# A change to a kernel

A Trainium2 kernel in Tile for eight cores. Each change is traced through the code before it is run; then its result is given, and at the end why.

## The inputs

From the reference program:

~~~python
D_MODEL = 1024
BATCH = 1
SEQ = 512
DEPTH = 1
DEC_BATCH = 1
DEC_SEQ = 512
PAST_LEN = 128
GRID_W = 64
QBLK = 128
D_PLE = 256
EPS = 1e-6
H_A = 4
DH_A = 64
W_A = H_A * 2 * DH_A
H_B = 8
KV_B = 2
REP_B = H_B // KV_B
DH_B = 64
W_B = H_B * DH_B
ROPE_THETA = 10000.0
H_C = 8
DH_C = 64
W_C = H_C * DH_C
NA_ROWS = 8
NA_COLS = 16
T5_BUCKETS = 32
T5_MAX_DIST = 128
IN_SIZES = (
    2 * H_A * DH_A, 2 * H_A * DH_A, W_A, W_A,
    W_B, KV_B * DH_B, KV_B * DH_B, W_B,
    W_C, W_C, W_C, W_C,
    3 * D_MODEL,
)
IN_W = sum(IN_SIZES)
kernel_name = "hybrid_diff_gqa_natten_encoder"
_drawn_inputs = setup_float32
def setup_float32(seed: int = 0) -> dict:
    key = jax.random.key(0)
    ks = jax.random.split(key, 20)
    f32 = jnp.float32
    def nrm(k, shape, scale):
        return jax.random.normal(k, shape, f32) * scale
    return {
        "x_prompt": nrm(ks[0], (BATCH, SEQ, D_MODEL), 1.0),
        "x_sample": nrm(ks[1], (DEC_BATCH, DEC_SEQ, D_MODEL), 1.0),
        "p_prompt": nrm(ks[2], (DEPTH, BATCH, SEQ, D_PLE), 1.0),
        "p_sample": nrm(ks[3], (DEPTH, DEC_BATCH, DEC_SEQ, D_PLE), 1.0),
        "t5_table": nrm(ks[4], (T5_BUCKETS, 2 * H_A), 0.2),
        "pre_norm_g": 1.0 + nrm(ks[5], (DEPTH, D_MODEL), 0.1),
        "w_in": nrm(ks[6], (DEPTH, D_MODEL, IN_W), D_MODEL ** -0.5),
        "lambda_qk": nrm(ks[7], (DEPTH, 4, DH_A), 0.1),
        "subln_g": 1.0 + nrm(ks[8], (DEPTH, 2 * DH_A), 0.1),
        "q_norm_g": 1.0 + nrm(ks[9], (DEPTH, DH_B), 0.1),
        "k_norm_g": 1.0 + nrm(ks[10], (DEPTH, DH_B), 0.1),
        "na_rpb": nrm(ks[11], (DEPTH, H_C, 2 * NA_ROWS - 1, 2 * NA_COLS - 1), 0.2),
        "w_branch_a": nrm(ks[12], (DEPTH, W_A, D_MODEL), W_A ** -0.5),
        "w_branch_b": nrm(ks[13], (DEPTH, W_B, D_MODEL), W_B ** -0.5),
        "w_branch_c": nrm(ks[14], (DEPTH, W_C, D_MODEL), W_C ** -0.5),
        "w_out": nrm(ks[15], (DEPTH, D_MODEL, D_MODEL), D_MODEL ** -0.5),
        "post_norm_g": 1.0 + nrm(ks[16], (DEPTH, D_MODEL), 0.1),
        "w_ple_proj": nrm(ks[17], (DEPTH, D_PLE, D_MODEL), D_PLE ** -0.5),
        "w_ple_gate": nrm(ks[18], (DEPTH, D_MODEL, D_MODEL), D_MODEL ** -0.5),
    }
def setup_float32(seed=0):
    import zlib
    import numpy as np
    out = dict(_drawn_inputs(seed))
    spreads = {}
    factors = {'q_norm_g': 8.0, 'k_norm_g': 8.0, 'na_rpb': 3.795}
    for name, (base, spread) in spreads.items():
        noise = np.random.default_rng([zlib.crc32(name.encode()), seed]).standard_normal(out[name].shape)
        drawn = base * np.exp(spread * noise) if base else spread * noise
        out[name] = __import__('jax').numpy.asarray(drawn.astype(out[name].dtype))
    for name, factor in factors.items():
        out[name] = (out[name] * factor).astype(out[name].dtype)
    return out
def setup_inputs():
    return {k: jnp.asarray(v).astype(jnp.bfloat16) for k, v in setup_float32(0).items()}
~~~

## The kernel

This version passes the check below.

~~~python
import math
import numpy as np
import concourse.bass as bass
from concourse import mybir
BF = mybir.dt.bfloat16
F32 = mybir.dt.float32
ACTF = mybir.ActivationFunctionType
ALU = mybir.AluOpType
AX = mybir.AxisListType
GROUPS = [list(range(8))]
EPS = 1e-6
NEG = -1e30
def input_shard_spec():
    return {}
def _t5_onehot():
    rel = np.arange(-511, 512)
    nb, max_exact = 16, 8
    ret = np.where(rel > 0, nb, 0)
    n = np.abs(rel)
    nf = np.maximum(n, 1).astype(np.float32)
    large = max_exact + (
        np.log(nf / np.float32(max_exact)) / np.float32(math.log(128 / max_exact)) * np.float32(nb - max_exact)
    ).astype(np.int32)
    large = np.minimum(large, nb - 1)
    bucket = ret + np.where(n < max_exact, n, large)
    oh = np.zeros((32, 1024), np.float32)
    oh[bucket, np.arange(1023)] = 1.0
    return oh
def _rope():
    t = np.arange(512)
    row, col = (t // 64).astype(np.float32), (t % 64).astype(np.float32)
    inv = np.float32(10000.0) ** (-np.arange(16, dtype=np.float32) / np.float32(16))
    ang = np.stack([row[:, None] * inv, col[:, None] * inv], axis=1)
    ang = np.stack([ang, ang], axis=2)
    cos, sin = np.cos(ang), np.sin(ang).copy()
    sin[:, :, 0, :] *= -1.0
    return cos.reshape(512, 64), sin.reshape(512, 64)
def _np_bf16(a):
    return np.asarray(a).astype(mybir.dt.np(BF))
def kernel(tc, ins, outs):
    nc = tc.nc
    xp, xs = ins["x_prompt"], ins["x_sample"]
    w_in = ins["w_in"]
    pid = nc.partition_id()
    s = pid % 2
    j = pid // 2
    kvg = pid // 4
    ident_d = nc.inline_tensor(_np_bf16(np.eye(128)), name="c_ident")
    oh_d = nc.inline_tensor(_np_bf16(_t5_onehot()), name="c_onehot")
    cos, sin = _rope()
    rope_np = np.stack([cos, sin], axis=1).reshape(4, 128, 2, 64).transpose(1, 2, 0, 3)
    rope_d = nc.inline_tensor(np.ascontiguousarray(rope_np.astype(np.float32)), name="c_rope")
    qc = np.arange(64)
    sc = np.clip(qc - 8, 0, 48)
    ok = (qc[None, :] >= sc[:, None]) & (qc[None, :] < sc[:, None] + 16)
    cm = np.where(ok, 0.0, NEG)[::-1]
    cmask_d = nc.inline_tensor(_np_bf16(np.concatenate([cm, cm], 0)), name="c_cmask")
    scr_a = nc.dram_tensor("scr_a", [2, 1024], BF)
    scr_c = nc.dram_tensor("scr_c", [2, 576], BF)
    zpad_d = nc.inline_tensor(_np_bf16(np.zeros((2, 48))), name="c_zpad")
    zpad2_d = nc.inline_tensor(_np_bf16(np.zeros((2, 63))), name="c_zpad2")
    with (
        tc.sbuf_pool(name="cst", bufs=1) as cp,
        tc.sbuf_pool(name="wrk", bufs=2) as wk,
        tc.psum_pool(name="ps", bufs=2) as ps,
    ):
        with tc.manual_schedule(engines={mybir.EngineType.SP, mybir.EngineType.Pool}):
            ident = cp.tile([128, 128], BF, name="ident")
            nc.sync.dma_start(out=ident[:], in_=ident_d[:, :])
            xt = cp.tile([128, 4, 1024], BF, name="xt", tag="s0")
            for rb in range(4):
                nc.sync.dma_start(out=xt[:, rb, :], in_=xp[0, rb * 128:(rb + 1) * 128, :], cond=(s == 0))
                nc.sync.dma_start(out=xt[:, rb, :], in_=xs[0, rb * 128:(rb + 1) * 128, :], cond=(s != 0))
            t5t = cp.tile([32, 2], BF, name="t5t")
            oh = cp.tile([32, 1024], BF, name="oh", tag="thg")
            preg = cp.tile([128, 8], BF, name="preg")
            gq = cp.tile([128, 4, 64], BF, name="gq")
            with nc.allow_non_contiguous_dma(reason="small"):
                nc.gpsimd.dma_start(out=t5t[:], in_=ins["t5_table"][:, bass.ds(j * 2, 2)])
                nc.gpsimd.dma_start(out=oh[:], in_=oh_d[:, :])
                nc.sync.dma_start(out=preg[:], in_=ins["pre_norm_g"][0, :].rearrange("(k p) -> p k", p=128))
            nc.gpsimd.dma_start(
                out=scr_c[:, 48:513],
                in_=ins["na_rpb"][0, bass.ds(j * 2, 2), :, :].rearrange("h a b -> h (a b)"),
            )
            nc.gpsimd.dma_start(out=scr_c[:, 0:48], in_=zpad_d[:, :])
            nc.gpsimd.dma_start(out=scr_c[:, 513:576], in_=zpad2_d[:, :])
            def wslice(col, n):
                return w_in[0, :, bass.ds(col, n)].rearrange("(k p) n -> p k n", p=128)
            tcols = [j * 128, 512 + j * 128, 3328 + j * 128, 3840 + j * 128, 1536 + j * 128, 2816 + j * 128, 4864 + j * 128]
            wTall = cp.tile([128, 8, 8, 128], BF, name="wTall", tag="s1")
            wT = [wTall[:, i] for i in range(7)]
            wV = cp.tile([128, 8, 512], BF, name="wV", tag="s2")
            def ldT(i):
                nc.sync.dma_start(out=wT[i], in_=wslice(tcols[i], 128))
            nc.sync.dma_start(out=wV[:, :, 64:128], in_=wslice(2560 + kvg * 64, 64))
            nc.sync.dma_start(out=wV[:, :, 0:64], in_=wslice(2688 + kvg * 64, 64))
            nc.sync.dma_start(out=wV[:, :, 128:256], in_=wslice(2048 + j * 128, 128))
            fb = cp.tile([128, 2, 16, 64], BF, name="fb")
            for a in range(2):
                nc.gpsimd.memset(fb[:, :, 15 * a:15 * a + 1, :], 0.0)
                for h in range(2):
                    nc.gpsimd.dma_start(
                        out=fb[a * 64:(a + 1) * 64, h, a:a + 15, :],
                        in_=bass.AP(scr_c, h * 576, [[1, 64], [31, 15], [1, 64]]),
                    )
            rope = cp.tile([128, 2, 4, 64], F32, name="rope", tag="mT")
            nc.gpsimd.dma_start(out=rope[:], in_=rope_d[:, :, :, :])
            for i, nm in enumerate(["q_norm_g", "k_norm_g"]):
                nc.gpsimd.dma_start(out=gq[:, 2 * i, :], in_=ins[nm][0, :].partition_broadcast(128))
            cmask = cp.tile([128, 64], BF, name="cmask")
            nc.gpsimd.dma_start(out=cmask[:], in_=cmask_d[:, :])
            lam_in = cp.tile([128, 4, 64], BF, name="lam_in")
            nc.gpsimd.dma_start(out=lam_in[:], in_=ins["lambda_qk"][0, :, :].partition_broadcast(128))
            sgc = cp.tile([128, 1], BF, name="sgc")
            with nc.allow_non_contiguous_dma(reason="small"):
                nc.gpsimd.dma_start(out=sgc[:], in_=ins["subln_g"][0, :].unsqueeze(1))
            ldT(0)
            ldT(1)
            relp = [ps.tile([2, 512], F32, name="pj", bufs=2) for _ in range(2)]
            relb = cp.tile([2, 1024], BF, name="relb", tag="mtile")
            for c in range(2):
                nc.tensor.matmul(relp[c][:], lhsT=t5t[:], rhs=oh[:, c * 512:(c + 1) * 512], start=True, stop=True)
                nc.vector.tensor_copy(out=relb[:, c * 512:(c + 1) * 512], in_=relp[c][:])
            nc.sync.dma_start(out=scr_a[:, :], in_=relb[:])
            tz = cp.tile([128, 2, 896], BF, name="tz")
            nc.sync.dma_start(out=tz[:], in_=bass.AP(scr_a, 0, [[1, 128], [1024, 2], [1, 896]]))
            nc.sync.dma_start(out=wV[:, :, 256:384], in_=wslice(1024 + j * 128, 128))
            nc.sync.dma_start(out=wV[:, :, 384:512], in_=wslice(4352 + j * 128, 128))
            for i in (4, 5, 2, 3, 6):
                ldT(i)
            xo = cp.tile([128, 1024], BF, name="xo")
            po = cp.tile([128, 256], BF, name="po")
            for h, (xx, pp) in enumerate([(xp, ins["p_prompt"]), (xs, ins["p_sample"])]):
                nc.sync.dma_start(out=xo[h * 64:(h + 1) * 64, :], in_=xx[0, bass.ds(pid * 64, 64), :])
                nc.sync.dma_start(out=po[h * 64:(h + 1) * 64, :], in_=pp[0, 0, bass.ds(pid * 64, 64), :])
            wg = [cp.tile([128, 8, 512], BF, name=f"wg{c}", tag="s0" if c == 0 else f"wg{c}") for c in range(6)]
            wb = cp.tile([128, 12, 1024], BF, name="wb")
            for c in (1, 2, 3, 4, 5, 0):
                nc.sync.dma_start(
                    out=wg[c][:], in_=w_in[0, :, 5376 + c * 512:5376 + (c + 1) * 512].rearrange("(k p) n -> p k n", p=128)
                )
            for b, nm in enumerate(["w_branch_a", "w_branch_b", "w_branch_c"]):
                nc.sync.dma_start(out=wb[:, 4 * b:4 * b + 4, :], in_=ins[nm][0, :, :].rearrange("(k p) n -> p k n", p=128))
            nhalf = cp.tile([128, 16], F32, name="nhalf")
            nc.vector.memset(nhalf[:], -0.5)
            identf = cp.tile([128, 128], F32, name="identf")
            nc.gpsimd.tensor_copy(out=identf[:], in_=ident[:])
            preg32 = cp.tile([128, 8], F32, name="preg32")
            nc.vector.tensor_copy(out=preg32[:], in_=preg[:])
            v = cp.tile([128, 4, 5, 66], BF, name="v")
            nc.gpsimd.memset(v[:, :, 0:2, 64:66], 1.0)
            nc.gpsimd.memset(v[:, :, 2:5, 64:66], 2.0)
            def rsqrt(out, in_, n):
                nc.gpsimd.tensor_tensor(out=out, in0=in_, in1=nhalf[:, 0:n], op=ALU.pow)
            ssq = cp.tile([128, 8], F32, name="ssq")
            rx = cp.tile([128, 8], F32, name="rx")
            hT = cp.tile([128, 8, 512], BF, name="hT", tag="s3")
            def row_factor(src, i, eng):
                junk = wk.tile([128, 1024], BF, name="junk")
                if eng:
                    nc.scalar.activation(junk[:], src, ACTF.Square, accum_out=ssq[:, i:i + 1])
                else:
                    nc.vector.tensor_tensor_reduce(
                        out=junk[:], in0=src, in1=src, scale=1.0, scalar=0.0, op0=ALU.mult, op1=ALU.add,
                        accum_out=ssq[:, i:i + 1],
                    )
                nc.vector.tensor_scalar(
                    out=ssq[:, i:i + 1], in0=ssq[:, i:i + 1], scalar1=1.0 / 1024, scalar2=EPS, op0=ALU.mult, op1=ALU.add
                )
            flip = [0]
            def evac(out, in_):
                flip[0] ^= 1
                if flip[0]:
                    nc.scalar.copy(out=out, in_=in_)
                else:
                    nc.vector.tensor_copy(out=out, in_=in_)
            def xposed(src, dst, rows, act):
                for kg in range(2):
                    tp = ps.tile([128, 4, 128], BF, name="tp", bufs=2)
                    for k in range(4):
                        nc.tensor.transpose(tp[:, k, :], src[:, (kg * 4 + k) * 128:(kg * 4 + k + 1) * 128], ident[:])
                    if kg and act:
                        for k in range(4):
                            nc.scalar.activation(
                                dst[:, 4 + k, rows], tp[:, k, :], ACTF.Copy, scale=preg32[:, 4 + k:5 + k]
                            )
                    else:
                        nc.vector.tensor_tensor(
                            out=dst[:, kg * 4:kg * 4 + 4, rows], in0=tp[:],
                            in1=preg[:, kg * 4:kg * 4 + 4].unsqueeze(2).to_broadcast([128, 4, 128]), op=ALU.mult,
                        )
            for rb in range(4):
                xposed(xt[:, rb, :], hT, slice(rb * 128, (rb + 1) * 128), rb < 3)
            for rb in range(4):
                row_factor(xt[:, rb, :], rb, rb % 2 == 0)
            rsqrt(rx[:, 0:4], ssq[:, 0:4], 4)
            tabq = cp.tile([128, 2, 4, 2, 64], F32, name="tabq", tag="wpe")
            tabk = cp.tile([128, 2, 4, 64], F32, name="tabk")
            gsw = gq[:].rearrange("p (i c) (a h f) -> p i c a h f", c=2, a=2, h=2)
            for i in range(2):
                for hh in range(2):
                    nc.gpsimd.tensor_copy(out=gsw[:, i, 1, :, hh, :], in_=gsw[:, i, 0, :, 1 - hh, :])
            for c in range(2):
                for h in range(2):
                    nc.vector.scalar_tensor_tensor(
                        out=tabq[:, c, :, h, :], in0=rope[:, c], scalar=0.125,
                        in1=gq[:, c, :].unsqueeze(1).to_broadcast([128, 4, 64]), op0=ALU.mult, op1=ALU.mult,
                    )
                nc.gpsimd.tensor_tensor(
                    out=tabk[:, c], in0=rope[:, c], in1=gq[:, 2 + c, :].unsqueeze(1).to_broadcast([128, 4, 64]), op=ALU.mult
                )
            RB = cp.tile([128, 512], F32, name="RB", tag="x1T")
            rps = ps.tile([128, 512], F32, name="pj", bufs=2)
            for rb in range(4):
                nc.tensor.matmul(rps[:, rb * 128:(rb + 1) * 128], lhsT=rx[:, rb:rb + 1].to_broadcast([128, 128]), rhs=identf[:], start=True, stop=True)
            nc.scalar.copy(out=RB[:], in_=rps[:])
            bqk = cp.tile([128, 4, 192], F32, name="bqk", tag="x1")
            bk, bq = bqk[:, :, 0:64], bqk[:, :, 64:192]
            def token_proj(rb, part):
                p = ps.tile([128, 512], F32, name="pj", bufs=2)
                c = part * 256
                for k in range(8):
                    nc.tensor.matmul(
                        p[:, 0:256], lhsT=hT[:, k, rb * 128:(rb + 1) * 128], rhs=wV[:, k, c:c + 256],
                        start=(k == 0), stop=(k == 7),
                    )
                if part == 0:
                    nc.scalar.activation(bqk[:, rb, :], p[:, 64:256], ACTF.Copy, scale=rx[:, rb:rb + 1])
                    nc.vector.tensor_scalar(
                        out=v[:, rb, 2, 0:64], in0=p[:, 0:64], scalar1=rx[:, rb:rb + 1], scalar2=None, op0=ALU.mult
                    )
                else:
                    pv4 = p[:, 0:256].rearrange("p (g d) -> p g d", d=64)
                    nc.scalar.activation(v[:, rb, 0:2, 0:64], pv4[:, 0:2], ACTF.Copy, scale=rx[:, rb:rb + 1])
                    nc.vector.tensor_scalar(
                        out=v[:, rb, 3:5, 0:64], in0=pv4[:, 2:4], scalar1=rx[:, rb:rb + 1], scalar2=None, op0=ALU.mult
                    )
            def projT(i):
                p = ps.tile([128, 512], F32, name="pj", bufs=2)
                for k in range(8):
                    nc.tensor.matmul(p[:], lhsT=wT[i][:, k, :], rhs=hT[:, k, :], start=(k == 0), stop=(k == 7))
                return p
            def proj_qk(i, scale, name, rev=0):
                p = projT(i)
                t = cp.tile([128, 512], BF, name=name)
                o, a, r = t[:], p[:], RB[:]
                if rev:
                    o, a, r = (z.rearrange("p (a b) -> p a b", b=rev) for z in (o, a, r))
                    o = o[:, :, ::-1]
                nc.vector.scalar_tensor_tensor(out=o, in0=a, scalar=scale, in1=r, op0=ALU.mult, op1=ALU.mult)
                return t
            ysend = [cp.tile([128, 512], BF, name=f"ysend{b}") for b in range(3)]
            yrecv = [cp.tile([128, 8, 64], BF, name=f"yrecv{b}") for b in range(3)]
            gT = [None] * 3
            def gate(b):
                p = projT(4 + b)
                gx = wk.tile([128, 512], BF, name="gx")
                nc.vector.tensor_tensor(out=gx[:], in0=p[:], in1=RB[:], op=ALU.mult)
                th = wk.tile([128, 512], BF, name="th")
                nc.scalar.activation(th[:], gx[:], ACTF.Tanh, scale=0.5)
                g = cp.tile([128, 512], BF, name=f"gT{b}")
                nc.vector.scalar_tensor_tensor(out=g[:], in0=th[:], scalar=1.0, in1=gx[:], op0=ALU.add, op1=ALU.mult)
                if b == 0:
                    nc.vector.tensor_scalar(out=g[:], in0=g[:], scalar1=sg4[:], scalar2=None, op0=ALU.mult)
                gT[b] = g
            def softmax_T(S, bias_ap, scale_ap=None):
                nmx = wk.tile([128, 1], F32, name="nmx", bufs=6)
                P = wk.tile([128, 512], BF, name="P", bufs=3)
                if bias_ap is not None:
                    t = wk.tile([128, 512], F32, name="t", tag="t", bufs=3)
                    nc.vector.tensor_tensor_reduce(
                        out=t[:], in0=S[:], in1=bias_ap, scale=-1.0, scalar=3.0e38, op0=ALU.add, op1=ALU.min,
                        accum_out=nmx[:],
                    )
                    nc.scalar.activation(P[:], t[:], ACTF.Exp, bias=nmx[:], scale=-1.0)
                else:
                    nc.vector.tensor_reduce(out=nmx[:], in_=S[:], axis=AX.X, op=ALU.max, negate=True)
                    nc.scalar.activation(P[:], S[:], ACTF.Exp, bias=nmx[:], scale=1.0)
                tp = ps.tile([128, 4, 128], BF, name="tp", bufs=2)
                for kb in range(4):
                    nc.tensor.transpose(tp[:, kb, :], P[:, kb * 128:(kb + 1) * 128], ident[:])
                PT = wk.tile([128, 4, 128], BF, name="PT", bufs=3)
                nc.vector.tensor_copy(out=PT[:], in_=tp[:])
                return PT
            def pv(PT, v, n):
                o = ps.tile([128, 132], F32, name="o", bufs=2)
                for kb in range(4):
                    nc.tensor.matmul(o[:, 0:n], lhsT=PT[:, kb, :], rhs=v(kb), start=(kb == 0), stop=(kb == 3))
                return o
            def finish(b, qb, yn):
                rev = [128, 128, 64][b]
                def rows(ap):
                    ap = ap.rearrange("p (a r) -> p a r", r=rev)
                    return ap if b == 1 else ap[:, :, ::-1]
                tp = ps.tile([128, 4, 128], BF, name="tp", bufs=2)
                nc.tensor.transpose(tp[:, 0, :], yn[:], ident[:])
                nc.vector.tensor_tensor(
                    out=rows(ysend[b][:, qb * 128:(qb + 1) * 128]), in0=tp[:, 0, :].rearrange("p (a r) -> p a r", r=rev),
                    in1=rows(gT[b][:, qb * 128:(qb + 1) * 128]), op=ALU.mult,
                )
            def exchange(b):
                with tc.collective(replica_groups=GROUPS, shared_outs=[yrecv[b][:]], sems=1, stream=f"y{b}") as cc:
                    (recv,) = cc.sems
                    inc = cc.remote_dma_broadcast_einops(
                        yrecv[b][:], ysend[b][:], remote_sem=recv, rearrange="R p (S r) -> S p R r", sizes={"r": 64}
                    )
                    cc.wait_inc(recv, inc, acquire=[yrecv[b][:]])
            def attn_A():
                for qb in range(4):
                    os_ = []
                    for m in range(2):
                        S = ps.tile([128, 512], F32, name="S", bufs=2)
                        nc.tensor.matmul(
                            S[:], lhsT=aqT[m * 64:(m + 1) * 64, qb * 128:(qb + 1) * 128], rhs=akT[m * 64:(m + 1) * 64, :],
                            start=True, stop=True,
                        )
                        off = 384 - 128 * qb
                        PT = softmax_T(S, tz[:, m, off:off + 512])
                        os_.append(pv(PT, lambda kb: v[:, kb, 0:2, 0:65], 130))
                    rl = wk.tile([128, 2], F32, name="rl")
                    for m in range(2):
                        nc.vector.reciprocal(out=rl[:, m:m + 1], in_=os_[m][:, 129:130])
                    nc.vector.tensor_tensor(out=rl[:, 1:2], in0=rl[:, 1:2], in1=lam[:], op=ALU.mult)
                    t1 = wk.tile([128, 128], F32, name="t1")
                    nc.scalar.activation(
                        t1[:].rearrange("p (g d) -> p g d", g=2),
                        os_[1][:, 0:130].rearrange("p (g d) -> p g d", g=2)[:, :, 0:64], ACTF.Copy, scale=rl[:, 1:2],
                    )
                    y = wk.tile([128, 128], F32, name="y")
                    nc.vector.scalar_tensor_tensor(
                        out=y[:].rearrange("p (g d) -> p g d", g=2),
                        in0=os_[0][:, 0:130].rearrange("p (g d) -> p g d", g=2)[:, :, 0:64], scalar=rl[:, 0:1],
                        in1=t1[:].rearrange("p (g d) -> p g d", g=2), op0=ALU.mult, op1=ALU.subtract,
                    )
                    ss = wk.tile([128, 1], F32, name="ss")
                    junk = wk.tile([128, 128], F32, name="junk2")
                    nc.vector.tensor_tensor_reduce(
                        out=junk[:], in0=y[:], in1=y[:], scale=1.0, scalar=0.0, op0=ALU.mult, op1=ALU.add, accum_out=ss[:]
                    )
                    nc.vector.tensor_scalar(
                        out=ss[:], in0=ss[:], scalar1=1.0 / 128, scalar2=EPS, op0=ALU.mult, op1=ALU.add
                    )
                    r = wk.tile([128, 1], F32, name="r")
                    rsqrt(r[:], ss[:], 1)
                    yn = wk.tile([128, 128], BF, name="yn")
                    nc.vector.tensor_scalar(out=yn[:], in0=y[:], scalar1=r[:], scalar2=None, op0=ALU.mult)
                    finish(0, qb, yn)
            def attn_BC(b, qk, v, bias):
                for qb in range(4):
                    yn = wk.tile([128, 128], BF, name="yn")
                    for h in range(2):
                        S = ps.tile([128, 512], F32, name="S", bufs=2)
                        ql, kr = qk(h)
                        nc.tensor.matmul(S[:], lhsT=ql[:, qb * 128:(qb + 1) * 128], rhs=kr, start=True, stop=True)
                        PT = softmax_T(S, bias(h, qb))
                        o = pv(PT, lambda kb: v(h, kb), 65)
                        rl = wk.tile([128, 1], F32, name="rl1")
                        nc.vector.reciprocal(out=rl[:], in_=o[:, 64:65])
                        nc.scalar.activation(yn[:, h * 64:(h + 1) * 64], o[:, 0:64], ACTF.Copy, scale=rl[:])
                    finish(b, qb, yn)
            for rb in range(4):
                token_proj(rb, 0)
            sqk = cp.tile([128, 4, 3], F32, name="sqk")
            sq = cp.tile([128, 4, 192], F32, name="sq", tag="thg")
            nc.vector.tensor_tensor(out=sq[:], in0=bqk[:], in1=bqk[:], op=ALU.mult)
            nc.vector.reduce_sum(out=sqk[:], in_=sq[:].rearrange("p a (h d) -> p a h d", d=64), axis=AX.X)
            nc.vector.tensor_scalar(out=sqk[:], in0=sqk[:], scalar1=1.0 / 64, scalar2=EPS, op0=ALU.mult, op1=ALU.add)
            rqk = cp.tile([128, 4, 3], F32, name="rqk")
            nc.gpsimd.tensor_tensor(
                out=rqk[:].rearrange("p a b -> p (a b)"), in0=sqk[:].rearrange("p a b -> p (a b)"), in1=nhalf[:, 0:12],
                op=ALU.pow,
            )
            def rope_apply(x, tab, n, rscale, name):
                t1 = cp.tile([128, 4, n], F32, name=f"rp{name}", tag={"q": "pe", "k": "rpk"}[name])
                t2 = cp.tile([128, 4, n], F32, name=f"rp2{name}", tag="rp2")
                for rb in range(4):
                    xv = x[:, rb].rearrange("p (g h f) -> p g h f", h=2, f=16)
                    sv = tab[1][:, rb].rearrange("p (g h f) -> p g h f", h=2, f=16)
                    tv = t2[:, rb].rearrange("p (g h f) -> p g h f", h=2, f=16)
                    for hh in range(2):
                        nc.gpsimd.tensor_tensor(
                            out=tv[:, :, hh, :], in0=xv[:, :, 1 - hh, :], in1=sv[:, :, hh, :], op=ALU.mult
                        )
                nc.vector.tensor_tensor(out=t1[:], in0=x, in1=tab[0], op=ALU.mult)
                nc.vector.tensor_tensor(out=t1[:], in0=t1[:], in1=t2[:], op=ALU.add)
                return t1
            kn = cp.tile([128, 4, 2, 64], BF, name="kn")
            k32 = rope_apply(bk, [tabk[:, c] for c in range(2)], 64, None, "k")
            nc.vector.tensor_tensor(out=k32[:], in0=k32[:], in1=rqk[:, :, 0:1].to_broadcast([128, 4, 64]), op=ALU.mult)
            nc.scalar.copy(out=kn[:, :, 0, :], in_=k32[:])
            nc.vector.tensor_tensor(out=kn[:, :, 1, :], in0=k32[:], in1=kn[:, :, 0, :], op=ALU.subtract)
            q32 = rope_apply(bq, [tabq[:, c].rearrange("p a h d -> p a (h d)") for c in range(2)], 128, None, "q")
            qn = [cp.tile([128, 4, 2, 64], BF, name=f"qn{h}", tag=f"yo{h}") for h in range(2)]
            for h in range(2):
                for dd in range(2):
                    nc.vector.tensor_tensor(
                        out=qn[h][:, :, dd, :], in0=q32[:, :, h * 64:(h + 1) * 64],
                        in1=rqk[:, :, 1 + h:2 + h].to_broadcast([128, 4, 64]), op=ALU.mult,
                    )
            def tok2T(src, name):
                tp = ps.tile([128, 4, 128], BF, name="tp", bufs=2)
                for rb in range(4):
                    nc.tensor.transpose(tp[:, rb, :], src[:, rb].rearrange("p h d -> p (h d)"), ident[:])
                t = cp.tile([128, 512], BF, name=name)
                nc.scalar.copy(out=t[:], in_=tp[:].rearrange("p a d -> p (a d)"))
                return t
            aqT = proj_qk(0, 0.125, "aqT", 128)
            akT = proj_qk(1, 1.0, "akT")
            for rb in range(4):
                token_proj(rb, 1)
            lprod = cp.tile([128, 2, 64], F32, name="lprod")
            lamv = lam_in[:].rearrange("p (a b) d -> p a b d", a=2)
            nc.gpsimd.tensor_tensor(out=lprod[:], in0=lamv[:, :, 0, :], in1=lamv[:, :, 1, :], op=ALU.mult)
            lsum = cp.tile([128, 2], F32, name="lsum")
            nc.vector.reduce_sum(out=lsum[:], in_=lprod[:], axis=AX.X)
            lexp = cp.tile([128, 2], F32, name="lexp")
            nc.scalar.activation(lexp[:], lsum[:], ACTF.Exp)
            lam = cp.tile([128, 1], F32, name="lam")
            nc.vector.scalar_tensor_tensor(
                out=lam[:], in0=lexp[:, 0:1], scalar=0.2, in1=lexp[:, 1:2], op0=ALU.add, op1=ALU.subtract
            )
            sg4 = cp.tile([128, 1], F32, name="sg4")
            nc.vector.tensor_scalar(out=sg4[:], in0=sgc[:], scalar1=0.4, scalar2=None, op0=ALU.mult)
            for h in range(2):
                nc.gpsimd.tensor_tensor(
                    out=fb[:, h], in0=fb[:, h], in1=cmask[:].unsqueeze(1).to_broadcast([128, 16, 64]), op=ALU.add
                )
            gate(0)
            attn_A()
            exchange(0)
            bkT = tok2T(kn, "bkT")
            bqT = [tok2T(qn[h], f"bqT{h}") for h in range(2)]
            gate(1)
            attn_BC(1, lambda h: (bqT[h][:], bkT[:]), lambda h, kb: v[:, kb, 2, 0:65], lambda h, qb: None)
            exchange(1)
            cqT = proj_qk(2, 0.125, "cqT", 64)
            ckT = proj_qk(3, 1.0, "ckT")
            gate(2)
            wpe = cp.tile([128, 2, 1024], BF, name="wpe")
            nc.sync.dma_start(out=wpe[:], in_=ins["w_ple_proj"][0, :, :].rearrange("(k p) n -> p k n", p=128))
            wo = cp.tile([128, 8, 1024], BF, name="wo", tag="s1")
            wpg = [cp.tile([128, 4, 1024], BF, name=f"wpg{i}", tag=f"s{2 + i}") for i in range(2)]
            nc.sync.dma_start(out=wo[:], in_=ins["w_out"][0, :, :].rearrange("(k p) n -> p k n", p=128))
            for i in range(2):
                nc.sync.dma_start(
                    out=wpg[i][:], in_=ins["w_ple_gate"][0, i * 512:(i + 1) * 512, :].rearrange("(k p) n -> p k n", p=128)
                )
            pgb = cp.tile([128, 1024], BF, name="pgb", tag="rp2")
            nc.sync.dma_start(out=pgb[:], in_=ins["post_norm_g"][0, :].partition_broadcast(128))
            attn_BC(
                2, lambda h: (cqT[h * 64:(h + 1) * 64, :], ckT[h * 64:(h + 1) * 64, :]),
                lambda h, kb: v[:, kb, 3 + h, 0:65],
                lambda h, qb: fb[:, h, 7 - 2 * qb:15 - 2 * qb, :].rearrange("p a k -> p (a k)"),
            )
            exchange(2)
            row_factor(xo[:], 4, True)
            rsqrt(rx[:, 4:5], ssq[:, 4:5], 1)
            rxh = cp.tile([128, 1], F32, name="rxh")
            nc.vector.tensor_scalar(out=rxh[:], in0=rx[:, 4:5], scalar1=0.5, scalar2=None, op0=ALU.mult)
            hTo = cp.tile([128, 8, 128], BF, name="hTo")
            xposed(xo[:], hTo, slice(0, 128), False)
            pT = cp.tile([128, 2, 128], BF, name="pT")
            tp = ps.tile([128, 4, 128], BF, name="tp", bufs=2)
            for k in range(2):
                nc.tensor.transpose(tp[:, k, :], po[:, k * 128:(k + 1) * 128], ident[:])
            nc.vector.tensor_copy(out=pT[:], in_=tp[:, 0:2, :])
            thg = cp.tile([128, 6, 512], BF, name="thg")
            for c in range(6):
                p = ps.tile([128, 512], F32, name="pj", bufs=2)
                for k in range(8):
                    nc.tensor.matmul(p[:], lhsT=hTo[:, k, :], rhs=wg[c][:, k, :], start=(k == 0), stop=(k == 7))
                nc.scalar.activation(thg[:, c, :], p[:], ACTF.Tanh, scale=rxh[:])
            pe = cp.tile([128, 2, 512], BF, name="pe")
            for c in range(2):
                p = ps.tile([128, 512], F32, name="pj", bufs=2)
                for k in range(2):
                    nc.tensor.matmul(
                        p[:], lhsT=pT[:, k, :], rhs=wpe[:, k, c * 512:(c + 1) * 512], start=(k == 0), stop=(k == 1)
                    )
                nc.scalar.activation(pe[:, c, :], p[:], ACTF.Copy, scale=0.5)
            mtile = cp.tile([128, 1024], BF, name="mtile")
            for c in range(2):
                acc = None
                for b in range(3):
                    p = ps.tile([128, 512], F32, name="pj", bufs=2)
                    for k in range(4):
                        nc.tensor.matmul(
                            p[:], lhsT=yrecv[b][:, 2 * k:2 * k + 2, :].rearrange("p a r -> p (a r)"),
                            rhs=wb[:, 4 * b + k, c * 512:(c + 1) * 512], start=(k == 0), stop=(k == 3),
                        )
                    pr = wk.tile([128, 512], BF, name="pr", bufs=4)
                    nc.vector.scalar_tensor_tensor(
                        out=pr[:], in0=thg[:, 2 * b + c, :], scalar=1.0, in1=p[:], op0=ALU.add, op1=ALU.mult
                    )
                    if b == 0:
                        acc = pr
                    elif b == 1:
                        a2 = wk.tile([128, 512], BF, name="a2")
                        nc.vector.tensor_tensor(out=a2[:], in0=acc[:], in1=pr[:], op=ALU.add)
                        acc = a2
                    else:
                        nc.vector.tensor_tensor(out=mtile[:, c * 512:(c + 1) * 512], in0=acc[:], in1=pr[:], op=ALU.add)
            def transpose_rows(src, name):
                t = cp.tile([128, 8, 128], BF, name=name)
                for kg in range(2):
                    tp = ps.tile([128, 4, 128], BF, name="tp", bufs=2)
                    for k in range(4):
                        nc.tensor.transpose(tp[:, k, :], src[:, (kg * 4 + k) * 128:(kg * 4 + k + 1) * 128], ident[:])
                    evac(t[:, kg * 4:kg * 4 + 4, :], tp[:])
                return t
            mT = transpose_rows(mtile, "mT")
            zs = cp.tile([128, 2], F32, name="zs")
            zp = []
            for c in range(2):
                p = ps.tile([128, 512], F32, name="pj", bufs=2)
                for k in range(8):
                    nc.tensor.matmul(
                        p[:], lhsT=mT[:, k, :], rhs=wo[:, k, c * 512:(c + 1) * 512], start=(k == 0), stop=(k == 7)
                    )
                junk = wk.tile([128, 512], BF, name="junk3")
                nc.scalar.activation(junk[:], p[:], ACTF.Square, accum_out=zs[:, c:c + 1])
                zp.append(p)
            zt = cp.tile([128, 1], F32, name="zt")
            nc.vector.tensor_tensor(out=zt[:], in0=zs[:, 0:1], in1=zs[:, 1:2], op=ALU.add)
            nc.vector.tensor_scalar(out=zt[:], in0=zt[:], scalar1=1.0 / 1024, scalar2=4 * EPS, op0=ALU.mult, op1=ALU.add)
            zr = cp.tile([128, 1], F32, name="zr")
            rsqrt(zr[:], zt[:], 1)
            x1 = cp.tile([128, 1024], BF, name="x1")
            for c in range(2):
                sl = slice(c * 512, (c + 1) * 512)
                t = wk.tile([128, 512], BF, name="zt1")
                nc.vector.scalar_tensor_tensor(
                    out=t[:], in0=zp[c][:], scalar=zr[:], in1=pgb[:, sl], op0=ALU.mult, op1=ALU.mult
                )
                nc.vector.tensor_tensor(out=x1[:, sl], in0=t[:], in1=xo[:, sl], op=ALU.add)
            x1T = transpose_rows(x1, "x1T")
            gath = []
            for c in range(2):
                sl = slice(c * 512, (c + 1) * 512)
                p = ps.tile([128, 512], F32, name="pj", bufs=2)
                for k in range(8):
                    nc.tensor.matmul(p[:], lhsT=x1T[:, k, :], rhs=wpg[k // 4][:, k % 4, sl], start=(k == 0), stop=(k == 7))
                th = wk.tile([128, 512], BF, name="th")
                nc.scalar.activation(th[:], p[:], ACTF.Tanh, scale=0.5)
                t = wk.tile([128, 512], BF, name="ft")
                nc.vector.scalar_tensor_tensor(
                    out=t[:], in0=th[:], scalar=1.0, in1=pe[:, c, :], op0=ALU.add, op1=ALU.mult
                )
                yo = cp.tile([128, 512], BF, name=f"yo{c}")
                nc.vector.tensor_tensor(out=yo[:], in0=t[:], in1=x1[:, sl], op=ALU.add)
                every = cp.tile([128, 8, 512], BF, name=f"every{c}", tag=["wg1", "wg2"][c])
                with tc.collective(replica_groups=GROUPS, shared_outs=[every[:]], sems=1, stream=f"o{c}") as cc:
                    (recv,) = cc.sems
                    inc = cc.remote_dma_broadcast_einops(every[:], yo[:], remote_sem=recv, repeat="R p f -> S p R f")
                    cc.wait_inc(recv, inc, acquire=[every[:]])
                for si in range(2):
                    nc.sync.dma_start(
                        out=outs[si][0, :, sl].rearrange("(r p) d -> p r d", p=64), in_=every[si * 64:(si + 1) * 64, :, :]
                    )
~~~

## The check

Each version is built for the chip and then run in the instruction-level simulator with its race detector on. The run must end, and the outputs must be finite and agree with the reference within bounds. A version can fail by a data race, a semaphore race, a deadlock, NaN or inf, wrong values, a read of memory that it has not written, or a refusal by the build. The simulator fills memory that was never written with NaN and refuses most reads of bytes that still belong to an earlier tile. Tile gives a tile its slot at its first write; tiles of one tag take their slots in the order in which the code first writes them, while other ready work may be reordered; a deadlock over slots is found when the kernel is built. The race detector takes semaphore waits and drains, with what follows from them, as order. Queue order serves between TensorE's matmuls and transposes, except in the row-tile case below; on another engine it does not order a compute instruction's write after an earlier compute instruction's read, whatever the distance. It also counts as data races, when nothing orders them, two engines on one PSUM bank and 32-partition quadrant, reads included; two matmuls from different row tiles of one tiling mode into one bank and quadrant; and two Pool instructions in which different Q7 cores both read or both write the same 16 partitions, the cores being counted from each operand's start partition. A wait on an engine's compute instruction covers its earlier compute instructions. Most reads of SBUF or PSUM bytes last written under another tensor's name are refused, padding included.

## Change 1, to the kernel above

~~~diff
--- before.py
+++ after.py
@@ -64,13 +64,14 @@
         tc.sbuf_pool(name="wrk", bufs=2) as wk,
         tc.psum_pool(name="ps", bufs=2) as ps,
     ):
+        xt = cp.tile([128, 4, 1024], BF, name="xt", tag="s0")
+        for rb in range(4):
+            d0 = nc.sync.dma_start(out=xt[:, rb, :], in_=xp[0, rb * 128:(rb + 1) * 128, :], cond=(s == 0))
+            d1 = nc.sync.dma_start(out=xt[:, rb, :], in_=xs[0, rb * 128:(rb + 1) * 128, :], cond=(s != 0))
+            tc.declare_no_dep(d1.ins, d0.ins, reason="one of the two runs")
         with tc.manual_schedule(engines={mybir.EngineType.SP, mybir.EngineType.Pool}):
             ident = cp.tile([128, 128], BF, name="ident")
-            nc.sync.dma_start(out=ident[:], in_=ident_d[:, :])
-            xt = cp.tile([128, 4, 1024], BF, name="xt", tag="s0")
-            for rb in range(4):
-                nc.sync.dma_start(out=xt[:, rb, :], in_=xp[0, rb * 128:(rb + 1) * 128, :], cond=(s == 0))
-                nc.sync.dma_start(out=xt[:, rb, :], in_=xs[0, rb * 128:(rb + 1) * 128, :], cond=(s != 0))
+            nc.gpsimd.dma_start(out=ident[:], in_=ident_d[:, :])
             t5t = cp.tile([32, 2], BF, name="t5t")
             oh = cp.tile([32, 1024], BF, name="oh", tag="thg")
             preg = cp.tile([128, 8], BF, name="preg")
@@ -78,7 +79,7 @@
             with nc.allow_non_contiguous_dma(reason="small"):
                 nc.gpsimd.dma_start(out=t5t[:], in_=ins["t5_table"][:, bass.ds(j * 2, 2)])
                 nc.gpsimd.dma_start(out=oh[:], in_=oh_d[:, :])
-                nc.sync.dma_start(out=preg[:], in_=ins["pre_norm_g"][0, :].rearrange("(k p) -> p k", p=128))
+                nc.gpsimd.dma_start(out=preg[:], in_=ins["pre_norm_g"][0, :].rearrange("(k p) -> p k", p=128))
             nc.gpsimd.dma_start(
                 out=scr_c[:, 48:513],
                 in_=ins["na_rpb"][0, bass.ds(j * 2, 2), :, :].rearrange("h a b -> h (a b)"),
~~~

### Trace

1. The diff, hunk by hunk.
 - Hunk 1a: the tile `xt` (tag "s0", [128, 4, 1024] BF, 8 KiB per partition) and its eight conditional loads move from inside `tc.manual_schedule(engines={SP, Pool})` to just before it. Shapes, slices and conditions stay.
 - Hunk 1b: each pair of loads gets `tc.declare_no_dep(d1.ins, d0.ins, ...)`, so the xs load no longer depends on the xp load into the same `xt[:, rb, :]`.
 - Hunk 1c: the `ident` load moves from `nc.sync` to `nc.gpsimd`.
 - Hunk 2: the `preg` load moves from `nc.sync` to `nc.gpsimd`, within the same `allow_non_contiguous_dma`.

2. The conditions. `s = pid % 2`; d0 has `cond=(s == 0)`, d1 has `cond=(s != 0)`. On core 0, s = 0: d0 moves bytes, d1 does not. On core 1 the reverse. On cores 2 to 7 the same by parity. The conditions are complementary, so exactly one of each pair writes the 128 x 1024 elements of row block rb. For rb = 0 the slice is `xt[:, 0, :]`, for rb = 2 `xt[:, 2, :]`, for rb = 3 `xt[:, 3, :]`; blocks do not overlap. All four are filled on every core.

3. Does removing the d0 to d1 edge make a write-write race? Two writes by two DMAs to one slice with no wait would race if both ran. On any one core only one moves data. A dynamic detector sees one write. If the detector recorded the skipped DMA as a write, the pair would be flagged; but a DMA whose condition is false writes no bytes, and the check speaks of accesses to the same memory. No printed line makes the skipped one access `xt`. This closes on `cond=(s == 0)` against `cond=(s != 0)`.

4. Do the readers still wait for both? The first readers are the transposes in `xposed(xt[:, rb, :], ...)` on TensorE and `row_factor(xt[:, rb, :], rb, rb % 2 == 0)` on ScalarE and VectorE. Formerly d1 waited for d0, so a reader waiting for d1 had d0 through it. Now, if the dependency tracker kept only the last writer d1, a reader on core 0 would wait for d1's increment alone, and d1 does nothing there: the real data of d0 might not have landed. The question is whether the reader depends on d0.
 `declare_no_dep` names one pair, (d1, d0). The reader's pairs with d0 and with d1 are not named. Dependencies are kept from the tile's access history, read after write; a reader of `xt[:, 0, :]` overlaps the write of d0 as well as that of d1. Whether a full overwrite by d1 drops d0 from the history is not printed. A declaration that two writers are unordered is only usable if both stay as writers for later readers; the code shows nothing that hides d0. The doubt stays, small.

5. Does a wait on one DMA's semaphore prove the other? If d0 and d1 share one DMA semaphore, the wait is for the sum of both. The Trainium skill, on DMA engines, says that two DMAs in flight sharing one semaphore can let a partial count pass, and that only the full count means landed. A reader that waits for the count after both needs all increments of both, 32 for the pair, and cannot pass with any missing, provided nothing later on that semaphore has begun. Tile assigns lanes and counts among its 8 hardware DMA processors; the passing code has many SP loads without mutual data edges, as `wV` and the `ldT` loads show, so independent DMAs in flight are ordinary there. A skipped DMA must still post its increments, since in the former code d1 on core 0 waited for d0 and the readers for d1, with a skipped one in each pair. No new kind of wait arises; only the d1 wait on d0 goes.

6. Moving `xt` outside `manual_schedule`. Does the scheduler now order these loads anywhere? The SP loads before the block are eight with no inputs from on-chip data. `xt` is the first tile of tag "s0"; the other "s0" tile is `wg[0]`, written last in `for c in (1, 2, 3, 4, 5, 0)`. `xt` is first written before it in code, both formerly and now, so slot order is unchanged. `wg[0]` waits for the release of `xt` by the rb = 3 transposes and `row_factor`.
 Can that wait on SP lock? The `wg[0]` load precedes the `wb` loads and, later, the `wpe`, `wo`, `wpg` and `pgb` loads. The release of `xt` needs `ident`, `preg`, `preg32`, `ssq` and PSUM "tp". `ident` and `preg` formerly came on SP ahead of `wg[0]`; now they come on Pool. Their Pool place is early: `ident` first, `preg` fourth after `t5t` and `oh`. Nothing on Pool before them waits: `oh` is the first "thg" tile, `t5t` has its own tag. No cycle.

7. Could the automatic scheduler place the eight loads after part of the manual block? They are in program order before it, have no inputs and highest priority. Even if one were later on SP, the `wg[0]` slot needs `xt` written and released first, and the code order of first writes holds. The conditional loads read a register derived from `pid`, computed before. Closed by `pid = nc.partition_id()` standing above the pools.

8. `ident` on Pool. The source `ident_d` is BF and the tile BF, so no cast; a plain copy of 128 rows by 256 bytes. SWDGE accepts it. Readers: TensorE transposes, and `nc.gpsimd.tensor_copy(out=identf[:], in_=ident[:])` on Pool itself. The Pool reader needs a completion wait on its own queue's DMA; the DMA runs on a separate logical processor, and the same already holds for `cmask` and `gq`, loaded and read by Pool. In Pool order the ident load is first and the copy far later: no cycle.

9. `preg` on Pool. `rearrange("(k p) -> p k", p=128)` gives [128, 8] with 2-byte runs: 1024 elements, 1024 descriptors a side. Is that too much for the ring? Spread over 16 engines it is 64 each. The Trainium skill names too many descriptors for the carveout as a hang cause on the Pool queue. Compare loads already there: `fb` loads have 64 x 15 = 960 runs of 128 bytes each, four of them, and `cond`-free. 1024 is of that size. dtype is BF on both sides, the non-contiguous allowance still covers the line. `preg32` on VectorE and the `preg` multiply in `xposed` read it after a DMA wait.

10. Later Pool work: `memset(fb[:, :, 15 * a:15 * a + 1, :])`, the fb DMAs reading `scr_c`, rope and lambda loads. Their relative order is unchanged; two DMAs precede them now. `scr_c` writes and reads are tracked as before. No slot or size changes: `xt`, `ident`, `preg` keep their bytes, so SBUF space is the same.

11. Build rules: `declare_no_dep` takes `.ins`, and `dma_start` returns an instruction object whose `.ins` is used; nothing in the printed lines shows that a conditional `dma_start` returns otherwise. The call's exact reach is not shown.

12. Weighing. The riskiest new access is the `xposed` read of `xt[:, rb, :]` on cores with s = 0, where d0 holds the data and d1 is no longer behind it. It closes on the access history: the read overlaps both writes, and only the pair (d1, d0) is declared free. A race there, should the history keep only the last writer, is the leading residual. The write pair is closed by the complementary conditions, the slots by unchanged first-write order, and the two moved loads are plain same-dtype copies early on Pool. The forecast is that the version passes.

Verdict before the run: it passes the check (chance of passing: 80 in 100).

### Result

The version failed with a data race.

~~~text
concourse.bass_interp.WorkerRaceCondition: Worker process crashed during simulation: 1 (exit code 1), 3 (exit code 1), 5 (exit code 1)
Worker 1 raised bass_rust.RaceCondition: Single-core race (core 0)
READ(xt_110) without proper synchronization with prior op WRITE(xt_110) that updates DMAHW0_88 to 16, but this READ only waited on DMAHW0_88 >= 0. The prior op is SDMA packets on HWDGE queue of SP (qSPDynamicHW) engines 0,1,2,3,4,5,6,7,8,9,10,11,12,13,14,15 (#0 on engine 0).
Prior Instruction I-111 :  SP DMACopy out=[dt.bfloat16@xt_110_set:[[4096, 128], [1, 1024]], R64[SP_bcreg0_lo:SP_bcreg0_hi]] in=[dt.bfloat16@x_prompt_set:R[SP_tmp_2375][[1024, 128], [1, 1024]], R64[SP_bcreg0_lo:SP_bcreg0_hi]] queue=qSPDynamicHW mode=Copy oob_is_err=False cce_op=AluOpType.bypass single_packet=False ant_dge_precooked=True  update:S[DMAHW0_88]+=16 layer=timed_kernel
Current Instruction I-1831 :  PE Ldweights wait:S[DMAHW1_88]>=16 in=[dt.bfloat16@xt_110_set:[[4096, 128], [1, 128]]] is_transpose=True tile_size=(128, 128) tile_position=(0, 0)  layer=timed_kernel
Prior Instruction Traceback:
File "kernel.py", line 69, in kernel
d0 = nc.sync.dma_start(out=xt[:, rb, :], in_=xp[0, rb * 128:(rb + 1) * 128, :], cond=(s == 0))
Current Instruction Traceback:
File "kernel.py", line 195, in kernel
xposed(xt[:, rb, :], hT, slice(rb * 128, (rb + 1) * 128), rb < 3)
File "kernel.py", line 183, in xposed
nc.tensor.transpose(tp[:, k, :], src[:, (kg * 4 + k) * 128:(kg * 4 + k + 1) * 128], ident[:])
~~~

## Trying a fix

Step 4 named this fault: PE Ldweights I-1831 waits for DMAHW1_88>=16, likely the count of `d1`, and not for DMAHW0_88, which SP load I-111 (`d0`) raises to 16. A repair must order `d0` before the reader; `d1` waiting for `d0` does, so only `tc.declare_no_dep` goes.

~~~diff
--- before.py
+++ after.py
@@ -69,5 +69,4 @@
             d0 = nc.sync.dma_start(out=xt[:, rb, :], in_=xp[0, rb * 128:(rb + 1) * 128, :], cond=(s == 0))
             d1 = nc.sync.dma_start(out=xt[:, rb, :], in_=xs[0, rb * 128:(rb + 1) * 128, :], cond=(s != 0))
-            tc.declare_no_dep(d1.ins, d0.ins, reason="one of the two runs")
         with tc.manual_schedule(engines={mybir.EngineType.SP, mybir.EngineType.Pool}):
             ident = cp.tile([128, 128], BF, name="ident")
~~~

With the declaration gone, `d1` waits for `d0` into the same row block, and a reader that waits for `d1` has both, as in the passing kernel. The cure covers all four blocks and both kinds of reader. What remains new is the placement before the manual block and the `ident` and `preg` loads on Pool. The first fault may have hidden trouble there, yet slot order and bytes are unchanged and both copies are plain. Chance of passing: 90 in 100.

The patched version passed the check.

The run confirms that the restored wait of `d1` on `d0` suffices; the patched version was not run on a chip. The patch cures the fault and gives up the declared independence, so the second load of a block again waits for the first. That `DMAHW1_88` counts `d1` remains a guess, marked "likely". The passing run covers the moved loads too.

## Why change 1 failed

The result fits the rule that a full overwrite leaves only the last writer for readers to wait on; the tracker's code is not printed. Before the change, the second load's own wait carried the first.

Whether a chip would read stale `xt` is not settled: by the Trainium skill, page "DMA: Bandwidth & Descriptors", an engine's semaphore increment lands after its earlier writes, but how a skipped load posts its count is not printed. Nor does the message show that stale bytes were read: it names workers 1, 3 and 5 and, for worker 1, "core 0", without saying which `pid` that is. If core 0 has `pid` 0, the `d0` that it reports is the load whose condition is true.

The trace in hindsight. Step 4 asked the right question: "a reader on core 0 would wait for d1's increment alone". It then took it that "both stay as writers for later readers" and called the doubt small, and step 12 closed it as "the read overlaps both writes". Nothing printed supported that. The slices did show that `d1` covers every byte of `xt[:, rb, :]` that `d0` covers, so `d0` could reach the readers only through the removed edge unless the tracker kept superseded writers.

Step 5's case of one shared semaphore with 32 for the pair did not arise: the message shows the reader waiting on another semaphore than the one that `d0` raises. Its remark that "only the d1 wait on d0 goes" passed over the point that this wait was the readers' cover for `d0`. Step 2 holds: one load of each pair moves bytes. For step 3, the message reports no pair of writes; whether the detector records a skipped load as a write is not shown.

To carry over. When a change declares two writes of the same bytes independent, check how each later reader waits for the first one; if the second covers it fully, the reader may have reached the first only through the removed edge, even where conditions let just one of them run.
